# A change to a kernel

A Trainium2 kernel in raw Bass. Each change is traced through the code before it is run; then its result is given, and at the end why.

## The inputs

From the reference program:

~~~python
D_MODEL = 1024
BATCH = 1
SEQ = 256
DEPTH = 2
N_MIXERS = 2
N_A = (DEPTH + N_MIXERS - 1) // N_MIXERS
N_B = DEPTH // N_MIXERS
RWKV_HEAD = 64
RWKV_HEADS = D_MODEL // RWKV_HEAD
D_DECAY_LORA = max(32, int(round(1.8 * D_MODEL ** 0.5 / 32)) * 32)
D_AAA_LORA = max(32, int(round(1.8 * D_MODEL ** 0.5 / 32)) * 32)
D_MV_LORA = max(32, int(round(1.3 * D_MODEL ** 0.5 / 32)) * 32)
D_GATE_LORA = max(32, int(round(0.6 * D_MODEL ** 0.8 / 32)) * 32)
GN_EPS = RWKV_HEAD * 1e-5
ATT_HEADS = 16
ATT_HEAD_DIM = D_MODEL // ATT_HEADS
KV_LATENT = 128
IDX_HEADS = 8
IDX_DIM = 64
TOPK_MAX = 256
TOPK_DIV = 4
Q_BLOCK = 128
DSA_PROJ = ATT_HEADS * ATT_HEAD_DIM + KV_LATENT + IDX_HEADS * IDX_DIM + IDX_DIM + IDX_HEADS
REL_BUCKETS = 32
REL_MAX_DIST = 128
FFN_HIDDEN = -(-8 * D_MODEL // (3 * 256)) * 256
DEEPNORM_ALPHA = (2 * DEPTH) ** 0.25
DEEPNORM_BETA = (8 * DEPTH) ** -0.25
LN_EPS = 1e-5
DEPTH_2 = 4
N_MIXERS_2 = 3
N_FOX_LAYERS = (DEPTH_2 + 2) // 3
def setup_inputs(seed=0):
    out = dict(first_inputs(seed))
    for name, value in second_inputs(seed + 1).items():
        if name != "x":
            out[name + "_2"] = value
    return out
def setup_inputs(seed=0):
    import zlib
    import numpy as np
    out = dict(_drawn_inputs(seed))
    spreads = {}
    factors = {'rwkv_w1': 5.678,
     'rwkv_w2': 6.048,
     'rwkv_a1': 2.706,
     'rwkv_a2': 2.688,
     'rwkv_k_k': 5.525,
     'rwkv_k_a': 3.451,
     'rwkv_lnx_g': 4.338,
     'rwkv_lnx_b': 4.184,
     'dsa_kv_norm': 6.44,
     'fox_q_gain_2': 8.0,
     'fox_k_gain_2': 8.0,
     'gla_o_gain_2': 4.555,
     'gdn_o_gain_2': 5.702}
    for name, (base, spread) in spreads.items():
        noise = np.random.default_rng([zlib.crc32(name.encode()), seed]).standard_normal(out[name].shape)
        drawn = base * np.exp(spread * noise) if base else spread * noise
        out[name] = jnp.asarray(drawn.astype(out[name].dtype))
    for name, factor in factors.items():
        out[name] = (out[name] * factor).astype(out[name].dtype)
    return out
~~~

## The kernel

This version passes the check below. Parts that the changes do not touch are left out, as marked.

~~~python
from contextlib import ExitStack, contextmanager
import numpy as np
import concourse.bass as bass
from concourse import mybir
F32 = mybir.dt.float32
F32R = mybir.dt.float32r
U32 = mybir.dt.uint32
ALU = mybir.AluOpType
ACT = mybir.ActivationFunctionType
AX_X = mybir.AxisListType.X
P = 128
T = 256
NT = T // P
D = 1024
KD = D // P
COLS = 512
KG = 4
# ... lines 18 to 53 left out
    where, at = {}, 0
# ... lines 55 to 58 left out
class Core:
    def __init__(self, nc, a, ctx):
        self.nc, self.a, self.ctx = nc, a, ctx
        self.names = 0
        _, self.where = constants()
# ... lines 64 to 66 left out
        self.at = base
        self.x = self.fixed("x_res", [P, NT, D])
        self.con = self.fixed("con", [P, ncon])
        self.cols = self.fixed("cols", [P, 384])
# ... lines 71 to 74 left out
        self.s0 = self.at
# ... lines 76 to 80 left out
        self.s1 = self.hth_at
        self.s2 = top
        self.ps = ctx.enter_context(nc.psum_tensor("ps", [P, 8, COLS], F32))
# ... lines 84 to 87 left out
        self.direct = ctx.enter_context(nc.semaphore("w_raw_used"))
# ... lines 89 to 95 left out
    def fixed(self, name, shape, dt=F32):
# ... lines 97 to 100 left out
    def place(self, name, shape, offset, dt=F32):
        n = int(np.prod(shape[1:])) * 4
        assert offset + n <= 229344, (name, offset, n)
        self.names += 1
        return self.nc.alloc_sbuf_tensor_at(f"{name}_{self.names}", shape, dt, offset=offset)
# ... lines 106 to 112 left out
    def c(self, name, rows=P):
        at, w = self.where[name]
        return self.con[0:rows, at:at + w]
    def plan(self, name, w, blocks, direct=False):
        ktot = w.shape[0] // P
        job = []
        for cols in blocks:
            cols = cols if isinstance(cols, list) else [cols]
# ... lines 121 to 148 left out
    def issue_mod(self, sp, items):
        l, b = items[-1]
        self.issue(sp, self.mod[l, b][-1]["g"] + 1 + NRAW)
# ... lines 152 to 163 left out
        self.nc.vector.tensor_tensor(lo[:, s, 0:c["nk"], 0:c["width"]], self.raw[:, c["slot"], 0:c["nk"], 0:c["width"]],
                                     hi[:, s, 0:c["nk"], 0:c["width"]].bitcast(F32), ALU.subtract).then_inc(self.lo_done, 1)
    def keep_warm(self, n, bank=3, moving=None):
        moving = self.con[:, 0:COLS] if moving is None else moving
        for _ in range(n):
            self.nc.tensor.matmul(self.ps[:, bank, :], self.c("ident"), moving, start=True, stop=True)
# ... lines 170 to 208 left out
    def stage(self, name):
        nc = self.nc
        sems = {}
        def sem(what):
            if what not in sems:
                sems[what] = nc.alloc_semaphore(f"{name}_{what}", num=self.numbers.pop(0))
            return sems[what]
        with nc.Block() as block:
            yield block, sem
        if not self.at_end:
            numbers = [s.num for s in sems.values()]
            nc.clear_and_free_semaphores(list(sems.values()))
            self.numbers += self.cleared
            self.cleared = numbers
class Link:
    def __init__(self, eng, sem):
        self.eng, self.sem, self.n = eng, sem, 0
# ... lines 226 to 230 left out
    return ap.unsqueeze(len(ap.shape)).broadcast_to([*ap.shape, n])
def bc_out(ap, n):
    return ap.unsqueeze(1).broadcast_to([ap.shape[0], n, *ap.shape[1:]])
MU, NORM_W, COND = 0, 48, 80
# ... lines 235 to 245 stand in the diff
        if n >= 1:
            pe.wait_ge(sem("ada_part"), n)
        for c in core.mod[l, b]:
# ... lines 249 to 252 left out
                                          core.raw[:, c["slot"], j, :], start=(k < KG), stop=(k >= KG))
            r.then_inc(core.direct, 1)
    def pe_turn(self, pe, sem, n):
# ... lines 256 to 271 stand in the diff
        dve.wait_ge(sem("ada_turn"), len(self.items))
        n = 0
        while n < len(self.items):
# ... lines 275 to 279 left out
            core.nc.vector.scalar_tensor_tensor(core.modc[:, l, nb * b:nb * b + w], self.turned[:, nb * n:nb * n + w], one(b),
                                                core.cols[:, ADA_B + 48 * l + nb * b:ADA_B + 48 * l + nb * b + w],
                                                ALU.add, ALU.add).then_inc(sem("ada_cols"), 1)
            n = m
class AdaRows:
    def __init__(self, core, gate, columns, share, at):
        self.core, self.columns = core, columns
        self.items = [(gate, 2 * GT2), (gate, 2 * GT2 + 1)] + columns
        self.part = [core.gates[:, i * COLS:i * COLS + COLS] for i in range(2)]
        for _ in columns:
            self.part.append(core.place("ada_sum", [P, COLS], at)[:, :])
# ... lines 291 to 299 left out
        return sum(n for at, n in self.share.items() if at <= upto)
    def issue(self, sp, sem, upto):
        core = self.core
# ... lines 303 to 336 left out
    def turned(self, m):
        return self.core.ps[:, 7, 4 * m:4 * m + 4]
    def turn(self, pe, sem, lo, hi):
        for m in range(lo, hi):
# ... lines 341 to 344 left out
            r.then_inc(sem("ada_turn"), 1)
    def cols(self, dve, sem, lo, hi):
        core = self.core
        dve.wait_ge(sem("ada_turn"), hi)
        for m in range(lo, hi, 2):
            l, b = self.columns[m]
            one = 0.0 if b // 2 in (SH1, SH2) else 1.0
            core.nc.vector.scalar_tensor_tensor(core.modc[:, l, 4 * b:4 * b + 8], core.ps[:, 7, 4 * m:4 * m + 8], one,
                                                core.cols[:, ADA_B + 48 * l + 4 * b:ADA_B + 48 * l + 4 * b + 8],
                                                ALU.add, ALU.add).then_inc(sem("ada_cols"), 1)
def column(core, l, part):
    return core.modc[:, l, KD * part:KD * part + KD]
def stage_begin(core, items, h):
    nc, a, ps = core.nc, core.a, core.ps
    rows = core.place("rows", [P, 3, P], core.s0)
    cs = core.place("csig", [P, KD], core.s0 + 2048)
    crow = core.place("crow", [P, P], core.s0 + 2048 + 64)
    ada = Ada(core, core.s0 + 4096, items, 0, 1)
    scale, bias = column(core, 0, SC1), column(core, 0, SH1)
    rest = [c for l, b in items for c in core.mod[l, b]][-2]["g"]
    with core.stage("begin") as (block, sem):
        @block.sync
        def _(sp):
            def load(i, at, src):
                sp.dma_start(rows[at:at + src.shape[0], i, :], src).then_inc(sem("rows"), 16)
# ... lines 370 to 383 left out
        def _(pe):
            pe.wait_ge(sem("c"), 32)
            nc.tensor.transpose(ps[:, 3, 0:KD], crow[0:KD, :], core.c("ident", KD)[:, 0:KD]).then_inc(sem("c_turned"), 1)
            pe.wait_ge(sem("cond"), 1)
            ada.pe_sums(pe, sem, 0)
            pe.wait_ge(sem("ones"), 16)
            pe.wait_ge(sem("rows"), 16 * 6)
            for i, n in enumerate((80, P, 96)):
                r = nc.tensor.transpose(ps[:, 2, i * P:i * P + n], rows[0:n, i, :], core.c("ident", n)[:, 0:n])
            r.then_inc(sem("rows_turned"), 1)
            for n in range(1, len(items)):
                ada.pe_sums(pe, sem, n)
# ... lines 396 to 401 left out
                        r = nc.tensor.transpose(ps[:, 4 + b, j * T + t * P:j * T + t * P + P], core.x[:, t, k * P:k * P + P], core.c("ident"))
# ... lines 403 to 412 left out
                nc.scalar.copy(core.cols[:, i * P:i * P + n], ps[:, 2, i * P:i * P + n]).then_inc(sem("cols"), 1)
            for n in range(1, len(items)):
                ada.act_part(act, sem, n)
            act.wait_ge(sem("ada_cols"), 2)
# ... lines 417 to 427 left out
            dve.wait_ge(sem("cols"), 3)
            ada.dve_cols(dve, sem)
            dve.wait_ge(sem("ada_cols"), 2)
# ... lines 431 to 436 left out
class Splits:
    def __init__(self, core, names, ahead=None):
        self.core = core
# ... lines 440 to 444 left out
        core.rings = self.hi, self.lo
# ... lines 446 to 448 left out
        self.at = {c["g"]: n for n, c in enumerate(self.chunks)}
# ... lines 450 to 466 left out
class Turned:
    def __init__(self, core, split, src):
        self.core, self.split, self.src = core, split, src
        self.hi, self.lo = core.act_pair()
    def pe(self, pe, sem):
        nc, ps = self.core.nc, self.core.ps
# ... lines 473 to 476 left out
                    r = nc.tensor.transpose(ps[:, 4 + b, j * T + t * P:j * T + t * P + P], self.src[:, t, k * P:k * P + P], self.core.c("ident"))
# ... lines 478 to 497 left out
class Out:
    def __init__(self, core, tag, split, name, src, base=0, gate=None, tmp=None, sums=None):
        self.core, self.tag, self.split, self.src, self.base, self.gate, self.tmp, self.sums = core, tag, split, src, base, gate, tmp, sums
        self.job = core.jobs[name]
        self.e0, self.e1 = split.last(self.job[0]), split.last(self.job[1])
    def s(self, sem, what):
        return sem(f"{self.tag}_{what}")
    def bank(self, n, t):
        return 2 * ((self.base + n) % 2) + t
    def pe(self, pe, sem, between=None):
        core, s, y = self.core, self.split, self.src
# ... lines 509 to 513 left out
        elif self.gate:
            cols = column(core, *self.gate)
# ... lines 516 to 518 left out
                    r = core.nc.tensor.matmul(core.ps[:, 4 + h, j * P:j * P + P], cols[:, k:k + 1].broadcast_to([P, P]), core.c("ident"), start=True, stop=True)
# ... lines 520 to 538 left out
        core, nc = self.core, self.core.nc
# ... lines 540 to 553 left out
class Norm:
    def __init__(self, core, tag, out, name, at):
        self.core, self.tag, self.out, self.job, self.split = core, tag, out, core.jobs[name], out.split
# ... lines 557 to 571 left out
        core, nc, ps = self.core, self.core.nc, self.core.ps
# ... lines 573 to 575 left out
                r = nc.tensor.transpose(ps[:, 4 + 2 * t + h, j * P:j * P + P], src[:, t, k * P:k * P + P], core.c("ident"))
            r.then_inc(self.s(sem, "turn"), 1)
    def block(self, pe, sem, between):
        core, s = self.core, self.split
        core.mm_tiles(pe, self.job[0], s.hi, s.lo, self.hi, self.lo, lambda t: core.ps[:, self.out.bank(0, t), :], 2, None,
                      lambda t, k: pe.wait_ge(self.s(sem, "xlo"), 2 * t + k // 4), between)
    def bank(self, t, h, j):
        return self.core.ps[:, 4 + 2 * t + h, j * P:j * P + P]
    def scaled_high(self, act, sem, scale, t, h):
        act.wait_ge(self.s(sem, "turn"), 2 * t + h + 1)
# ... lines 586 to 620 left out
class Rms(Norm):
    def __init__(self, core, tag, out, name, scale, at):
        super().__init__(core, tag, out, name, at + 16384)
        self.scale = scale
        self.dump = core.place("squares", [P, NT, D], at + 8192)
# ... lines 626 to 662 left out
class LnRms(Norm):
    def __init__(self, core, tag, out, name, ln, scale, at, after):
        super().__init__(core, tag, out, name, at + 8192)
        self.ln, self.scale, self.after = ln, scale, after
        self.dump = core.place("squares", [P, NT, D], at)
        self.gb = core.place("ln_gb", [P, 2, D], self.mid)
# ... lines 669 to 718 left out
class Ln(Norm):
    def __init__(self, core, tag, out, name, ln, mod, at, after=None, sums=None):
        super().__init__(core, tag, out, name, at + 16384)
        self.ln, self.mod, self.after, self.sums = ln, mod, after, sums
# ... lines 723 to 736 left out
                    pe.wait_ge(sem("ada_cols"), 2)
# ... lines 738 to 750 left out
        act.wait_ge(self.s(sem, "turn"), 2 * t + h + 1)
# ... lines 752 to 777 left out
        nc, core = self.core.nc, self.core
        l, i = self.ln
        ml, sh, sc = self.mod
        at = KD * (2 * l + i)
# ... lines 782 to 795 left out
            dve.wait_ge(sem("ada_cols"), 2)
# ... lines 797 to 803 left out
        nc, core = self.core.nc, self.core
# ... lines 805 to 818 left out
    def __init__(self, core, norm, dst, side, scaled, silu=None):
        self.core, self.norm, self.dst, self.side, self.scaled, self.silu = core, norm, dst, side, scaled, silu
        self.split, self.job = norm.split, norm.job
# ... lines 822 to 824 left out
    def bank(self, n, t):
        return self.norm.out.bank(n, t)
    def pe(self, pe, sem):
        core, s, x = self.core, self.split, self.norm
# ... lines 829 to 840 left out
        at = 0
# ... lines 842 to 865 left out
    def __init__(self, core, norm, gh, gl, at):
        self.core, self.norm, self.hi, self.lo = core, norm, gh, gl
        self.split, self.job, self.nb = norm.split, norm.job, len(norm.job)
        self.act_s = core.place("ffn_s", [P, 2, NT, T], at)
        self.h_s = core.place("ffn_h", [P, 2, NT, T], at + 4096)
    def bank(self, n, t):
        return self.core.ps[:, self.norm.out.bank(n, t), :]
# ... lines 873 to 882 left out
        core, s, x = self.core, self.split, self.norm
# ... lines 884 to 895 left out
        nc, at = self.core.nc, self.split.first(self.job[0])
# ... lines 897 to 912 left out
        nc, at = self.core.nc, self.split.first(self.job[0])
# ... lines 914 to 934 left out
    def __init__(self, core, src, banks):
        self.core, self.src, self.banks = core, src, banks
        self.hi, self.lo = core.act_pair()
    def turn(self, pe, sem, t):
        core, nc, ps = self.core, self.core.nc, self.core.ps
# ... lines 940 to 942 left out
                r = nc.tensor.transpose(ps[:, self.banks[t] + h, j * P:j * P + P], self.src[:, t, k * P:k * P + P], core.c("ident"))
# ... lines 944 to 946 left out
    def bank(self, t, h):
        return self.core.ps[:, self.banks[t] + h, :].rearrange("p (k t) -> p k t", t=P)
# ... lines 949 to 956 left out
    def __init__(self, core, split, name, y):
        super().__init__(core, "y", split, name, y)
        self.list = [c for blk in self.job for c in blk]
    def bank(self, n, t):
        return 2 * (1 - t) + n % 2
    def part(self, pe, sem, m, t):
        core, s, c, y = self.core, self.split, self.list[m], self.src
# ... lines 964 to 973 left out
    def pe(self, pe, sem, between=None):
# ... lines 975 to 993 left out
def stage_seam(core, before, name, scale, at, dst, side, silu=None, ahead=None):
# ... lines 995 to 1010 left out
        def _(pe):
            if mixer is not None:
                mixer.pe(pe, sem, out)
            body.pe(pe, sem)
        @block.scalar
        def _(act):
            if mixer is not None:
                mixer.act(act, sem, split)
            body.act(act, sem)
        @block.vector
        def _(dve):
            if mixer is not None:
                mixer.dve(dve, sem, split)
            body.dve(dve, sem)
        @block.gpsimd
        def _(pool):
            if mixer is not None:
                mixer.pool(pool, sem)
            body.pool(pool, sem)
def stage_ffn(core, l, before, name, dst, side, scale=None, at=None, silu=None, ahead=None, bias=None):
    prev, y = before
    lead = core.s0 + 2 * 22528
# ... lines 1033 to 1043 left out
    sums = AdaRows(core, l, columns, share, gy + 8192)
# ... lines 1045 to 1083 left out
        def _(pe):
            body.pe(pe, sem)
        @block.scalar
        def _(act):
            body.act(act, sem)
        @block.vector
        def _(dve):
            body.dve(dve, sem)
        @block.gpsimd
        def _(pool):
            ln.pool(pool, sem)
            body.pool(pool, sem)
# ... lines 1096 to 1099 left out
    core.at_end = True
# ... lines 1101 to 1111 left out
        def _(pe):
            mixer.pe(pe, sem, out)
            out.pe(pe, sem)
        @block.scalar
        def _(act):
            mixer.act(act, sem, split)
            out.act(act, sem)
# ... lines 1119 to 1127 left out
    def __init__(self, core):
        o = core.s0
        self.r, self.k, self.v, self.lw, self.a, self.g = (
            core.place(n, [P, NT, D], o + 8192 * i) for i, n in enumerate(("r", "k", "v", "lw", "a", "g")))
        self.free = o + 6 * 8192
# ... lines 1133 to 1137 left out
    nc, a, ps = core.nc, core.a, core.ps
# ... lines 1139 to 1150 left out
    part = [slice(q * KG, q * KG + KG) for q in range(2)]
# ... lines 1152 to 1232 left out
def stage_rwkv_low(core, m, w, xs, low_w, key, at, free, later):
    nc, a, ps = core.nc, core.a, core.ps
# ... lines 1235 to 1249 left out
    with core.stage("rwkv_low") as (block, sem):
# ... lines 1251 to 1258 left out
            sp.dma_start(w["rows"][:, 2, :], a["rwkv_r_k"].rearrange("a h j -> a (h j)").broadcast_to([P, D])).then_inc(sem("r_k"), 16)
# ... lines 1260 to 1331 left out
        def _(pool):
            nc.gpsimd.tensor_tensor(st[:, 32:64], st[:, 32:64], core.c("mhalf")[:, 0:32], ALU.pow).then_inc(sem("rn"), 1)
        @block.vector
        def _(dve):
            link = Link(dve, sem("dve"))
# ... lines 1337 to 1352 left out
class MidMemory:
    def __init__(self, core, m, w):
        at, top = m.free, w["top"]
        self.gram = core.place("gram", [P, 2 * H64, 2 * P], at)
        at += 32768
        self.turned = core.place("turned", [P, 2 * NT, KD, 2, P], at)
# ... lines 1359 to 1371 left out
def stage_rwkv_mid(core, m, w, items):
    nc, ps = core.nc, core.ps
    mm = MidMemory(core, m, w)
    gram, turned, kgram, low, up, state = mm.gram, mm.turned, mm.kgram, mm.low, mm.up, mm.state
    Y, rows, bvg, gl = m.r, w["rows"], mm.bvg, m.g
    rhs = (m.a[:, 1, :], m.k[:, 1, :])
    ada = Ada(core, w["ada_at"], items, 6, 7)
    table = BiasTable(core)
    units = [(u // KD, u % KD) for u in range(NT * KD)]
# ... lines 1381 to 1390 left out
    with core.stage("rwkv_mid") as (block, sem):
# ... lines 1392 to 1395 left out
                sp.dma_start(rows[:, i, :], core.a[n].broadcast_to([P, D])).then_inc(sem("rows"), 16)
# ... lines 1397 to 1672 left out
        def _(dve):
# ... lines 1674 to 1694 left out
            for j in range(31):
                n, c = 31 - j, j + 1
                part = mm.tmp[:, 0:n * c].rearrange("p (r c) -> p r c", c=c)
# ... lines 1698 to 1788 left out
            ada.dve_cols(dve, sem)
# ... lines 1790 to 1803 left out
    def put(name, shape):
        nonlocal at
        w[name] = core.place(name, shape, at)
        at += -(-int(np.prod(shape[1:])) * 4 // 32) * 32
# ... lines 1808 to 1818 left out
AH = 16
LAT = 128
IH = 8
TOPK = 64
DSA_N = D + LAT + IH * 64 + 64 + IH
TAKEN = -3.0e38
ROW = 384
class BiasTable:
    def __init__(self, core):
        self.core = core
        self.u, self.relb = core.gates[0:AH, 0:ROW], core.gates[0:32, ROW:ROW + AH]
# ... lines 1830 to 1835 left out
    def act(self, act, sem):
        act.wait_ge(sem("u_mm"), 1)
        self.core.nc.scalar.copy(self.u, self.core.ps[0:AH, 7, 0:ROW]).then_inc(sem("u"), 1)
    def store(self, pool, sem):
# ... lines 1840 to 1843 left out
        gpsimd.dma_start(a["bias_rows"], a["bias_row"].unsqueeze(1).broadcast_to([AH, P, ROW])).then_inc(sem("row_copies"), 16)
# ... lines 1845 to 1848 left out
def pick(link, core, w, t):
# ... lines 1850 to 1857 left out
def score_sums(dve, link, core, w, t, ready):
    nk = P * (t + 1)
    for h in range(IH):
# ... lines 1861 to 1863 left out
        frm = w["relu"][:, slot, at:at + nk]
        link(core.nc.vector.scalar_tensor_tensor(w["score"][:, t, 0:nk], frm, w["wi"][:, t, h:h + 1], other, ALU.mult, ALU.add))
def dsa_sides(core, w, sums):
    nc, a, ps = core.nc, core.a, core.ps
    proj, st, ckv, kdup, kvn = w["proj"], w["st"], w["ckv"], w["kdup"], w["kvn"]
# ... lines 1869 to 1872 left out
            side[eng, n] = fn
        return add
    @on("sync", 0)
# ... lines 1876 to 1884 stand in the diff
        for t in range(NT):
            nc.scalar.activation(ckv[:, t, :], proj[:, t, c_kv:c_kv + LAT], ACT.Square, accum_out=st[:, t:t + 1]).then_inc(sem("ss"), 1)
    @on("dve", 0)
    def _(dve, sem):
        dve.wait_ge(sem("ss"), 2)
        nc.vector.tensor_scalar(st[:, 2:4], st[:, 0:2], 1.0 / LAT, RMS_EPS, ALU.mult, ALU.add).then_inc(sem("kms"), 1)
    @on("pool", 0)
    def _(pool, sem):
        pool.wait_ge(sem("kms"), 1)
        nc.gpsimd.tensor_tensor(st[:, 4:6], st[:, 2:4], core.c("mhalf")[:, 0:2], ALU.pow).then_inc(sem("krstd"), 1)
    @on("act", 1)
    def _(act, sem):
        act.wait_ge(sem("taken"), 2 * NT)
        for t in range(NT):
            for j in range(2):
                nc.scalar.copy(kdup[:, t, 64 * j:64 * j + 64], proj[:, t, c_ki:c_ki + 64]).then_inc(sem("kdup"), 1)
        for b, dst in enumerate((w["qit"][:, 0:2, :], w["qit"][:, 2:4, :], w["kc"][:, :, :])):
# ... lines 1902 to 1904 left out
        for b in range(2):
            nc.scalar.activation(w["relu"][:, b, :], ps[:, 4 + b, :], ACT.Relu).then_inc(sem("relu"), 1)
    @on("act", 2)
    def _(act, sem):
        for n, b in enumerate((6, 7, 4, 5)):
# ... lines 1910 to 1912 left out
            nc.scalar.activation(w["relu"][:, (n + 2) % 4, :], ps[:, b, :], ACT.Relu).then_inc(sem("relu"), 1)
    @on("dve", 1)
    def _(dve, sem):
        link = w["link"] = Link(dve, sem("dve"))
        dve.wait_ge(sem("taken"), 2 * NT)
        for t in range(NT):
            nc.vector.tensor_scalar(w["wi"][:, t, :], proj[:, t, c_wi:c_wi + IH], float(IH ** -0.5 * 64 ** -0.5), None,
# ... lines 1920 to 1922 left out
        for t in range(NT):
            nc.vector.scalar_tensor_tensor(ckv[:, t, :], proj[:, t, c_kv:c_kv + LAT], st[:, 4 + t:5 + t], kvn[:, :],
                                           ALU.mult, ALU.mult).then_inc(sem("ckv"), 1)
        sums.cols(dve, sem, 4, 6)
        dve.wait_ge(sem("wi"), NT)
        score_sums(dve, link, core, w, 0, lambda h: dve.wait_ge(sem("relu"), min(h + 1, 2)))
# ... lines 1929 to 1934 stand in the diff
            rows, at = slice(64 * (h % 2), 64 * (h % 2) + 64), (h - h0) // 2 * nk
            r = nc.tensor.matmul(ps[:, banks[h % 2], at:at + nk], w["qit"][rows, h // 2, t * P:t * P + P], w["kc"][rows, 0, 0:nk],
                                 start=True, stop=True)
# ... lines 1938 to 1940 left out
    def _(pe, sem):
        pe.wait_ge(sem("taken"), 2 * NT)
        sums.turn(pe, sem, 4, 6)
        for b in range(2):
            for j in range(2):
                for t in range(NT):
                    c0 = c_qi + (2 * b + j) * P
                    r = nc.tensor.transpose(ps[:, 4 + b, j * T + t * P:j * T + t * P + P], proj[:, t, c0:c0 + P], core.c("ident"))
            r.then_inc(sem("iturn"), 1)
        pe.wait_ge(sem("kdup"), 4)
        pe.wait_ge(sem("ckv"), 2)
        for j in range(2):
            for t in range(NT):
                r = nc.tensor.transpose(ps[:, 6, j * T + t * P:j * T + t * P + P], (kdup, ckv)[j][:, t, :], core.c("ident"))
        r.then_inc(sem("iturn"), 1)
    @on("pe", (2, 0, 1))
    def _(pe, sem):
        pe.wait_ge(sem("iout"), 3)
        scores(pe, sem, 0, (4, 5), 0)
    @on("pe", (2, 1, 0))
    def _(pe, sem):
        pe.wait_ge(sem("ada_cols"), 3)
        scores(pe, sem, 1, (6, 7), 0)
    @on("pe", (2, 1, 1))
    def _(pe, sem):
# ... lines 1966 to 2070 stand in the diff
            for n, (t, g) in enumerate(units):
# ... lines 2072 to 2077 stand in the diff
        def _(dve):
# ... lines 2079 to 2091 stand in the diff
                nc.vector.tensor_scalar(mx[:, 32 + 4 * n:36 + 4 * n], mx[:, 4 * n:4 * n + 4], -1.0, None, ALU.mult).then_inc(sem("nmax"), 1)
            def scaled(n):
                t, g = units[n]
                dve.wait_ge(sem("exp"), 4 * n + 4)
                nc.vector.reciprocal(sm[:, 32 + 4 * n:36 + 4 * n], sm[:, 4 * n:4 * n + 4]).then_inc(sem("rsum"), 1)
# ... lines 2097 to 2117 stand in the diff
            def exps(n):
                t, g = units[n]
                nk = P * (t + 1)
                act.wait_ge(sem("nmax"), n + 1)
                for j in range(4):
# ... lines 2123 to 2138 stand in the diff
    def put(name, shape):
        nonlocal at
        w[name] = core.place(name, shape, at)
        at += -(-int(np.prod(shape[1:])) * 4 // 32) * 32
    put("proj", [P, NT, DSA_N])
    put("o", [P, NT, D])
    put("bias", [P, AH, T])
    for name, shape in (("st", [P, 8]), ("wi", [P, NT, IH]), ("top", [P, NT, 8]), ("ckv", [P, NT, LAT]), ("kvn", [P, LAT]),
                        ("kc", [P, 2, T]), ("sel", [P, NT, T])):
        put(name, shape)
    lead = core.s0 + 2 * 22528
    assert at <= lead
    at = lead + 24832
    for name, shape in (("qit", [P, 4, T]), ("relu", [P, 4, COLS]), ("score", [P, NT, T]), ("work", [P, NT, T])):
        put(name, shape)
    w["kdup"] = core.place("kdup", [P, NT, P], lead + 24832 + 4096 + 3 * 2048)
# ... lines 2155 to 2174 stand in the diff
def fox_sides(core, w, i):
    nc, a, ps = core.nc, core.a, core.ps
    st, sq, gains, fb, lf, tmp = w["st"], w["sq"], w["gains"], w["fb"], w["lf"], w["tmp"]
    by_head = lambda x: x[:, :, :].rearrange("p i (h j) -> p (i h) j", j=P)
# ... lines 2179 to 2186 left out
    def _(sp, sem):
        sp.dma_start(w["grow"][0:1, :], a["fox_q_gain_2"][i:i + 1, :]).then_inc(sem("gain"), 16)
        sp.dma_start(w["grow"][1:2, :], a["fox_k_gain_2"][i:i + 1, :]).then_inc(sem("gain"), 16)
        sp.dma_start(fb[:, :], a["fox_b_f_2"][i:i + 1, :].broadcast_to([P, FH])).then_inc(sem("fb"), 16)
# ... lines 2191 to 2202 left out
    def _(act, sem):
        act.wait_ge(sem("f_abs"), 1)
        nc.scalar.activation(tmp[:, 1, :], tmp[:, 1, :], ACT.Exp, scale=-1.0).then_inc(sem("fe"), 1)
        act.wait_ge(sem("fe"), 1)
        nc.scalar.activation(tmp[:, 1, :], tmp[:, 1, :], ACT.Ln, bias=core.c("ones")[:, 0:1]).then_inc(sem("fe"), 1)
    @on("dve", 2)
    def _(dve, sem):
        dve.wait_ge(sem("fe"), 2)
        dve.wait_ge(sem("f"), 3)
        nc.vector.tensor_tensor(fl, tmp[:, 0, :], tmp[:, 1, :], ALU.subtract).then_inc(sem("lf"), 1)
    @on("pe", 2)
    def _(pe, sem):
        pe.wait_ge(sem("lf"), 1)
        pe.wait_ge(sem("ntri"), 2)
        nc.tensor.matmul(ps[0:FH, 6, 0:T], lf[:, 0, :], w["ntri"][:, :], start=True, stop=False)
        nc.tensor.matmul(ps[0:FH, 6, P:T], lf[:, 1, :], w["ntri"][:, 0:P], start=False, stop=True).then_inc(sem("ncum_mm"), 1)
    @on("act", 3)
    def _(act, sem):
        act.wait_ge(sem("ncum_mm"), 1)
        nc.scalar.copy(w["ncum"][0:FH, :], ps[0:FH, 6, 0:T]).then_inc(sem("ncum"), 1)
    @on("dve", 0)
    def _(dve, sem):
        nc.vector.tensor_copy(w["ntri"][:, 0:P], core.c("neg_tri")).then_inc(sem("ntri"), 1)
        nc.vector.memset(w["ntri"][:, P:T], -1.0).then_inc(sem("ntri"), 1)
    @on("pe", 1)
    def _(pe, sem):
        pe.wait_ge(sem("gain"), 32)
        nc.tensor.transpose(ps[:, 7, 0:2], w["grow"][0:2, :], core.c("ident", 2)[:, 0:2]).then_inc(sem("gt"), 1)
    def squares(s):
        def fn(act, sem):
            act.wait_ge(sem("taken"), NT * (2 * s + 3))
            if s == 0:
                act.wait_ge(sem("gt"), 1)
                nc.scalar.activation(gains[:, 0:1], ps[:, 7, 0:1], ACT.Copy, scale=float(P ** -0.5)).then_inc(sem("gains"), 1)
# ... lines 2237 to 2282 left out
    def turned(s):
# ... lines 2284 to 2298 left out
class FoxMix(Mixer):
    def __init__(self, core, w):
        self.core, self.w = core, w
        self.y = Tiles(core, w["o"], (0, 4))
        self.units = [(t, g) for t in range(NT) for g in range(2)]
    def bank(self, n):
        return (0, 1, 2, 0)[n]
# ... lines 2306 to 2310 left out
    def logits(self, pe, sem, n):
# ... lines 2312 to 2359 left out
    def act(self, act, sem, split):
        nc, lg, mx, sm = self.core.nc, self.w["lg"], self.w["mx"], self.w["sm"]
# ... lines 2362 to 2374 left out
    def moved(self, eng, copy, sem, n):
        t, pt = self.units[n][0], self.w["pt"]
# ... lines 2377 to 2381 left out
    def dve(self, dve, sem, split):
        nc, w = self.core.nc, self.w
        lg, mx, sm, o = w["lg"], w["mx"], w["sm"], w["o"]
# ... lines 2385 to 2393 left out
        def scaled(n):
# ... lines 2395 to 2399 left out
            cols = slice(g * COLS, g * COLS + COLS)
# ... lines 2401 to 2419 left out
def fox(core, layer, i, before):
    at = core.s0
    w = {}
    def put(name, shape):
        nonlocal at
        w[name] = core.place(name, shape, at)
        at += -(-int(np.prod(shape[1:])) * 4 // 32) * 32
    put("proj", [P, NT, FOX_N])
    proj, wide = w["proj"], in_width(FOX_N)
# ... lines 2429 to 2450 left out
LV = 256
GLA_N = 3 * D + 16
def gla_sides(core, w, i):
    nc, a, ps = core.nc, core.a, core.ps
    q, k, gl, la, tmp = w["q"], w["k"], w["gl"], w["la"], w["tmp"]
    ep, en, qt, kt, glt, up = w["ep"], w["en"], w["qt"], w["kt"], w["glt"], w["up"]
# ... lines 2457 to 2462 left out
    def _(sp, sem):
        sp.dma_start(w["rows"][:, :], a["gla_o_gain_2"][i:i + 1, :].broadcast_to([P, LV])).then_inc(sem("gain"), 16)
    @on("act", 6)
    def _(act, sem):
        act.wait_ge(sem("gain"), 16)
    @on("pool", 0)
    def _(pool, sem):
        nc.gpsimd.memset(up[0:32, :], 0.0).then_inc(sem("blank"), 1)
        pool.wait_ge(sem("blank"), 1)
        nc.gpsimd.dma_start(up[0:16, :], a["gla_w_gate_up_2"][i]).then_inc(sem("up"), 16)
        nc.gpsimd.dma_start(up[32:33, :], a["gla_b_gate_2"][i:i + 1, :]).then_inc(sem("up"), 16)
    @on("dve", 0)
    def _(dve, sem):
        nc.vector.memset(glt[0:32, :], 0.0).then_inc(sem("one"), 1)
        nc.vector.memset(glt[32:33, :], 1.0).then_inc(sem("one"), 1)
# ... lines 2478 to 2484 left out
    def _(act, sem):
        act.wait_ge(sem("glt_mm"), 1)
        act.wait_ge(sem("one"), 2)
        nc.scalar.copy(glt[0:16, :], ps[0:16, 4, 0:T]).then_inc(sem("glt"), 1)
# ... lines 2489 to 2511 left out
    def _(dve, sem):
        for t in range(NT):
            dve.wait_ge(sem("ln"), t + 1)
            nc.vector.scalar_tensor_tensor(la[:, t, :], ps[:, 5 + t, :], 0.0, tmp[:, t, :], ALU.min, ALU.subtract).then_inc(sem("la"), 1)
# ... lines 2516 to 2550 left out
    def _(act, sem):
        for b in range(LH):
            act.wait_ge(sem("qk_turn"), b + 1)
            nc.scalar.copy((qt, kt)[b // 2][:, 2 * (b % 2):2 * (b % 2) + 2, :], ps[:, 4 + b, :].rearrange("p (k t) -> p k t", t=T)).then_inc(sem("qk_out"), 1)
    return side
class GlaMix(Mixer):
    def __init__(self, core, w):
        self.core, self.w = core, w
        self.y = Tiles(core, w["o"], (0, 4))
# ... lines 2560 to 2604 left out
    def dve(self, dve, sem, split):
# ... lines 2606 to 2610 left out
        def scaled(t):
            dve.wait_ge(sem("rstd_o"), t + 1)
            dve.wait_ge(sem("gz"), t + 1)
            for c in range(2):
                for h in (2 * c, 2 * c + 1):
                    cols = slice(h * LV, h * LV + LV)
# ... lines 2617 to 2647 left out
def gla(core, layer, i, before):
    at = core.s0
    w = {}
    def put(name, shape):
        nonlocal at
        w[name] = core.place(name, shape, at)
        at += -(-int(np.prod(shape[1:])) * 4 // 32) * 32
    put("proj", [P, NT, GLA_N])
    put("o", [P, NT, D])
    proj, wide = w["proj"], in_width(GLA_N)
# ... lines 2658 to 2667 left out
    part = at
# ... lines 2669 to 2679 left out
GDN_N = CONV_N + VH * P + 2 * VH
CK = CONV_N // P
def gdn_sides(core, w, i):
# ... lines 2683 to 2695 left out
    def turned(act, sem, c):
# ... lines 2697 to 2913 left out
    def __init__(self, core, w, at):
        self.core, self.w, self.mm = core, w, GdnMemory(core, at)
        self.y = Tiles(core, w["o"], (0, 4))
# ... lines 2917 to 3293 left out
    def put(name, shape):
        nonlocal at
        w[name] = core.place(name, shape, at)
        at += -(-int(np.prod(shape[1:])) * 4 // 32) * 32
# ... lines 3298 to 3393 left out
~~~

## The check

Each version is built for the chip and then run in the instruction-level simulator with its race detector on. The run must end, and the outputs must be finite and agree with the reference within bounds. A version can fail by a data race, a semaphore race, a deadlock, NaN or inf, wrong values, a read of memory that it has not written, or a refusal by the build. The simulator fills memory that was never written with NaN and refuses most reads of bytes that still belong to an earlier tile.

## Change 1, to the kernel above

~~~diff
--- before.py
+++ after.py
@@ -235,11 +235,12 @@
 CONV, LN_G, LN_B, ADA_B = 128, 192, 224, 256
 SH1, SC1, GT1, SH2, SC2, GT2 = range(6)
 class Ada:
-    def __init__(self, core, at, items, sums, turn, turn_at=0):
-        self.core, self.items = core, items
+    def __init__(self, core, at, items, sums, turn, turn_at=0, depth=2):
+        self.core, self.items, self.depth = core, items, depth
         self.sums = core.ps[:, sums, :]
         self.turned = core.ps[:, turn, turn_at:turn_at + 4 * len(items)]
-        self.part = [core.place("ada_part", [P, COLS], at + 2048 * i) for i in range(min(2, len(items)))]
+        spots = at if isinstance(at, list) else [at + 2048 * i for i in range(depth)]
+        self.part = [core.place("ada_part", [P, COLS], spot) for spot in spots[0:len(items)]]
     def pe_sums(self, pe, sem, n):
         core = self.core
         l, b = self.items[n]
@@ -256,16 +257,16 @@
         core = self.core
         pe.wait_ge(sem("ada_part"), n + 1)
         for j in range(COLS // P):
-            r = core.nc.tensor.matmul(self.turned[:, 4 * n + j:4 * n + j + 1], self.part[n % 2][:, j * P:j * P + P],
+            r = core.nc.tensor.matmul(self.turned[:, 4 * n + j:4 * n + j + 1], self.part[n % self.depth][:, j * P:j * P + P],
                                       core.c("ones")[:, 0:1], start=True, stop=True)
         r.then_inc(sem("ada_turn"), 1)
     def act_part(self, act, sem, n):
         core = self.core
         l, b = self.items[n]
         act.wait_ge(core.direct, core.mod[l, b][-1]["idx"] + 1)
-        if n >= 2:
-            act.wait_ge(sem("ada_turn"), n - 1)
-        core.nc.scalar.copy(self.part[n % 2][:, :], self.sums).then_inc(sem("ada_part"), 1)
+        if n >= self.depth:
+            act.wait_ge(sem("ada_turn"), n - self.depth + 1)
+        core.nc.scalar.copy(self.part[n % self.depth][:, :], self.sums).then_inc(sem("ada_part"), 1)
     def dve_cols(self, dve, sem):
         core, nb = self.core, COLS // P
         one = lambda b: 0.0 if b // 2 in (SH1, SH2) else 1.0
@@ -1876,9 +1877,11 @@
     def _(sp, sem):
         sp.dma_start(kvn[:, :], a["dsa_kv_norm"].broadcast_to([P, LAT])).then_inc(sem("kvn"), 16)
         sp.dma_start(w["uk"][:, :, :], a["dsa_w_uk"][0].rearrange("(k two) d c -> (two d) k c", two=2)).then_inc(sem("uk"), 16)
+        sp.dma_start(w["uv"][:, :, :], a["dsa_w_uv"][0].rearrange("h c d -> c h d")).then_inc(sem("uv"), 16)
     @on("sync", 1)
     def _(sp, sem):
         sp.wait_ge(sem("uk"), 16)
+        sp.wait_ge(sem("uv"), 16)
     @on("act", 0)
     def _(act, sem):
         act.wait_ge(sem("taken"), NT)
@@ -1929,6 +1932,7 @@
     @on("dve", 2)
     def _(dve, sem):
         pick(w["link"], core, w, 0)
+        score_sums(dve, w["link"], core, w, 1, lambda h: dve.wait_ge(sem("relu"), 3 + h % 2 + h // 4 * 2))
     def scores(pe, sem, t, banks, h0):
         nk, n = P * (t + 1), 8 // (t + 1)
         for h in range(h0, h0 + n):
@@ -1966,105 +1970,101 @@
         pe.wait_ge(sem("relu"), 2)
         scores(pe, sem, 1, (4, 5), 4)
     return side
-def stage_dsa_select(core, w, items):
+def stage_dsa_attend(core, w, items):
     nc, a, ps = core.nc, core.a, core.ps
-    ada = Ada(core, w["ada_at"], items, 0, 1)
-    with core.stage("dsa_select") as (block, sem):
+    proj, qt, kh, vh, uk, uv, ukt, kc = w["proj"], w["qt"], w["kh"], w["vh"], w["uk"], w["uv"], w["ukt"], w["kc"]
+    lg, bm, mx, sm, pt, o = w["lg"], w["bm"], w["mx"], w["sm"], w["pt"], w["o"]
+    units = [(t, g) for t in range(NT) for g in range(4)]
+    ada = Ada(core, w["ada_at"], items, 5, 7, T, len(items))
+    k_banks = (7, 4, 6, 7)
+    bank = lambda n, j: 2 * (n % 2) + j % 2
+    cols = lambda j, nk: slice(j // 2 * T, j // 2 * T + nk)
+    out = lambda n: ps[:, 7 - n % 2, 0:T]
+    with core.stage("dsa_attend") as (block, sem):
         @block.sync
         def _(sp):
-            sp.dma_start(w["uv"][:, :, :], a["dsa_w_uv"][0].rearrange("h c d -> c h d")).then_inc(sem("uv"), 16)
             core.issue_mod(sp, items)
-            sp.wait_ge(sem("uv"), 16)
-        @block.tensor
-        def _(pe):
+        def heads_in(pe):
+            for b in range(2):
+                for j in range(4):
+                    r = nc.tensor.transpose(ps[:, (4, 6)[b], j * P:j * P + P], uk[:, 4 * b + j, :], core.c("ident"))
+                r.then_inc(sem("uk_turn"), 1)
             for b in range(KD // 2):
                 for j in range(2):
                     for t in range(NT):
                         k = 2 * b + j
-                        r = nc.tensor.transpose(ps[:, b, j * T + t * P:j * T + t * P + P], w["proj"][:, t, k * P:k * P + P], core.c("ident"))
-                r.then_inc(sem("turn"), 1)
-            for h in range(AH):
-                rows = slice(64 * (h % 2), 64 * (h % 2) + 64)
-                if h % 4 == 0:
-                    pe.wait_ge(sem("qt"), h // 4 + 1)
-                if h >= 4:
-                    pe.wait_ge(sem("ql"), h - 3)
-                nc.tensor.matmul(ps[:, 4 + h % 4, 0:T], w["uk"][rows, h // 2, :], w["qt"][rows, h // 2, :],
-                                 start=True, stop=True).then_inc(sem("ql_mm"), 1)
-            for n in range(len(items)):
-                ada.pe_sums(pe, sem, n)
-                if n:
-                    ada.pe_turn(pe, sem, n - 1)
-            ada.pe_turn(pe, sem, len(items) - 1)
-        @block.scalar
-        def _(act):
+                        r = nc.tensor.transpose(ps[:, b, j * T + t * P:j * T + t * P + P], proj[:, t, k * P:k * P + P], core.c("ident"))
+                r.then_inc(sem("q_turn"), 1)
+        def keys(pe):
             for b in range(KD // 2):
-                act.wait_ge(sem("turn"), b + 1)
-                nc.scalar.activation(w["qt"][:, 2 * b:2 * b + 2, :], ps[:, b, :].rearrange("p (k t) -> p k t", t=T), ACT.Copy,
-                                     scale=64 ** -0.5).then_inc(sem("qt"), 1)
-            for h in range(AH):
-                act.wait_ge(sem("ql_mm"), h + 1)
-                nc.scalar.copy(w["ql"][:, h, :], ps[:, 4 + h % 4, 0:T]).then_inc(sem("ql"), 1)
-            for n in range(len(items)):
-                ada.act_part(act, sem, n)
-        @block.vector
-        def _(dve):
-            link = Link(dve, sem("dve"))
-            score_sums(dve, link, core, w, 1, lambda h: None)
-            pick(link, core, w, 1)
-            ada.dve_cols(dve, sem)
-def stage_dsa_attend(core, w, items):
-    nc, ps = core.nc, core.ps
-    lg, bm, mx, sm, pt, ol, o = w["lg"], w["bm"], w["mx"], w["sm"], w["pt"], w["ol"], w["o"]
-    units = [(t, g) for t in range(NT) for g in range(4)]
-    ada = Ada(core, w["ada_at"], items, 5, 7, T)
-    with core.stage("dsa_attend") as (block, sem):
-        @block.sync
-        def _(sp):
-            core.issue_mod(sp, items)
+                pe.wait_ge(sem("ukt"), b // 2 + 1 if b < 2 else 2)
+                if b == 1:
+                    pe.wait_ge(sem("ukt"), 1)
+                if b == 3:
+                    pe.wait_ge(sem("kh"), 1)
+                for j in range(2):
+                    r = nc.tensor.matmul(ps[:, k_banks[b], j * T:j * T + T], ukt[:, 2 * b + j, :], kc[:, 1, :], start=True, stop=True)
+                r.then_inc(sem("k_mm"), 1)
+        def values_in(pe):
+            for b in range(4):
+                pe.wait_ge(sem("qt"), b + 1)
+                t, c = b // 2, b % 2
+                nc.tensor.matmul(ps[:, b, :], kc[:, 1, t * P:t * P + P], uv[:, 8 * c:8 * c + 8, :].rearrange("p h d -> p (h d)"),
+                                 start=True, stop=True).then_inc(sem("v_mm"), 1)
         def logits(pe, n):
             t, g = units[n]
             nk = P * (t + 1)
+            if n < 2:
+                pe.wait_ge(sem("vh"), 2 * n + 2)
+                pe.wait_ge(sem("kh"), 4)
+            else:
+                pe.wait_ge(sem("max"), 4 * (n - 1))
             for j in range(4):
-                if n >= 2:
-                    pe.wait_ge(sem("max"), 4 * (n - 1))
-                r = nc.tensor.matmul(ps[:, 2 * (n % 2) + j // 2, (j % 2) * T:(j % 2) * T + nk],
-                                     w["ql"][:, 4 * g + j, t * P:t * P + P], w["kc"][:, 1, 0:nk], start=True, stop=True)
-            r.then_inc(sem("logits"), 1)
+                rows, h = slice(64 * (j % 2), 64 * (j % 2) + 64), 4 * g + j
+                r = nc.tensor.matmul(ps[:, bank(n, j), cols(j, nk)], qt[rows, h // 2, t * P:t * P + P], kh[rows, h // 2, 0:nk],
+                                     start=True, stop=True)
+                if j >= 2:
+                    r.then_inc(sem("logits"), 1)
         def values(pe, n):
             t, g = units[n]
-            pe.wait_ge(sem("ol"), n + 1)
-            if n:
-                pe.wait_ge(sem("o"), n)
-            if n in (1, 3):
-                ada.pe_turn(pe, sem, n // 2)
+            pe.wait_ge(sem("pt"), n + 1)
+            if n >= 2:
+                pe.wait_ge(sem("o"), n - 1)
+            if n == 4:
+                pe.wait_ge(sem("ada_cols"), 2)
             for j in range(4):
-                r = nc.tensor.matmul(ps[:, 7, j * 64:j * 64 + 64], ol[:, j, :], w["uv"][:, 4 * g + j, :], start=True, stop=True)
+                for b in range(t + 1):
+                    r = nc.tensor.matmul(out(n)[:, j * 64:j * 64 + 64], pt[:, n % 2, b, j, :], vh[:, b, (4 * g + j) * 64:(4 * g + j) * 64 + 64],
+                                         start=(b == 0), stop=(b == t))
             r.then_inc(sem("o_mm"), 1)
         @block.tensor
         def _(pe):
+            ada.pe_sums(pe, sem, 0)
+            heads_in(pe)
+            keys(pe)
+            ada.pe_sums(pe, sem, 1)
+            values_in(pe)
             logits(pe, 0)
             for n, (t, g) in enumerate(units):
                 if n + 1 < len(units):
                     logits(pe, n + 1)
                 if n in (0, 2):
-                    ada.pe_sums(pe, sem, n // 2)
+                    ada.pe_sums(pe, sem, 2 + n // 2)
                 pe.wait_ge(sem("exp"), 4 * (n + 1))
                 if n:
                     pe.wait_ge(sem("pt"), n)
                 if n == 4:
-                    pe.wait_ge(sem("ada_part"), 2)
+                    pe.wait_ge(sem("ada_part"), len(items))
                 for b in range(t + 1):
                     for j in range(4):
                         r = nc.tensor.transpose(ps[:, 4 + b, j * P:j * P + P], lg[:, n % 2, j, b * P:b * P + P], core.c("ident"))
                 r.then_inc(sem("turn"), 1)
                 if n:
                     values(pe, n - 1)
-                pe.wait_ge(sem("pt"), n + 1)
-                for b in range(t + 1):
-                    r = nc.tensor.matmul(ps[:, 6, :], w["ckv"][:, b, :], pt[:, b, :, :].rearrange("p h t -> p (h t)"),
-                                         start=(b == 0), stop=(b == t))
-                r.then_inc(sem("ol_mm"), 1)
+                if n == 4:
+                    pe.wait_ge(sem("o"), 3)
+                    for i in range(len(items)):
+                        ada.pe_turn(pe, sem, i)
             values(pe, len(units) - 1)
         @block.gpsimd
         def _(pool):
@@ -2072,6 +2072,8 @@
                 nk = P * (t + 1)
                 if n >= 2:
                     pool.wait_ge(sem("max"), 4 * (n - 1))
+                if n == 4:
+                    pool.wait_ge(sem("dve"), TOPK // 8 * 2 + 2)
                 nc.gpsimd.tensor_tensor(bm[:, n % 2, :, 0:nk], w["bias"][:, 4 * g:4 * g + 4, T - nk:T],
                                         bc_out(w["sel"][:, t, 0:nk], 4), ALU.add).then_inc(sem("bm"), 1)
         @block.vector
@@ -2079,13 +2081,12 @@
             def top(n):
                 t, g = units[n]
                 nk = P * (t + 1)
-                dve.wait_ge(sem("logits"), n + 1)
+                dve.wait_ge(sem("logits"), 2 * n + 2)
                 dve.wait_ge(sem("bm"), n + 1)
                 if n >= 2:
                     dve.wait_ge(sem("turn"), n - 1)
                 for j in range(4):
-                    nc.vector.tensor_tensor_reduce(out=lg[:, n % 2, j, 0:nk],
-                                                   in0=ps[:, 2 * (n % 2) + j // 2, (j % 2) * T:(j % 2) * T + nk],
+                    nc.vector.tensor_tensor_reduce(out=lg[:, n % 2, j, 0:nk], in0=ps[:, bank(n, j), cols(j, nk)],
                                                    in1=bm[:, n % 2, j, 0:nk], scale=1.0, scalar=-3.0e38,
                                                    op0=ALU.add, op1=ALU.max, accum_out=mx[:, 4 * n + j:4 * n + j + 1]).then_inc(sem("max"), 1)
                 dve.wait_ge(sem("max"), 4 * n + 4)
@@ -2097,21 +2098,22 @@
                 dve.wait_ge(sem("o_mm"), n + 1)
                 dve.wait_ge(sem("rsum"), n + 1)
                 nc.vector.tensor_tensor(o[:, t, 4 * g * 64:4 * g * 64 + 4 * 64].rearrange("p (h d) -> p h d", d=64),
-                                        ps[:, 7, 0:4 * 64].rearrange("p (h d) -> p h d", d=64),
+                                        out(n).rearrange("p (h d) -> p h d", d=64),
                                         bc_in(sm[:, 32 + 4 * n:36 + 4 * n], 64), ALU.mult).then_inc(sem("o"), 1)
+            link = Link(dve, sem("dve"))
+            pick(link, core, w, 1)
             top(0)
             for n, (t, g) in enumerate(units):
                 if n + 1 < len(units):
                     top(n + 1)
                 dve.wait_ge(sem("turn"), n + 1)
-                if n:
-                    dve.wait_ge(sem("ol_mm"), n)
-                nc.vector.tensor_copy(pt[:, 0:t + 1, :, :].rearrange("p b h t -> p b (h t)"), ps[:, 4:5 + t, :]).then_inc(sem("pt"), 1)
-                if n == 4:
-                    dve.wait_ge(sem("o_mm"), n)
-                    ada.dve_cols(dve, sem)
+                if n >= 2:
+                    dve.wait_ge(sem("o_mm"), n - 1)
+                nc.vector.tensor_copy(pt[:, n % 2, 0:t + 1, :, :].rearrange("p b h t -> p b (h t)"), ps[:, 4:5 + t, :]).then_inc(sem("pt"), 1)
                 if n:
                     scaled(n - 1)
+                if n == 4:
+                    ada.dve_cols(dve, sem)
             scaled(len(units) - 1)
         @block.scalar
         def _(act):
@@ -2123,16 +2125,27 @@
                     nc.scalar.activation(lg[:, n % 2, j, 0:nk], lg[:, n % 2, j, 0:nk], ACT.Exp,
                                          bias=mx[:, 32 + 4 * n + j:33 + 4 * n + j],
                                          accum_out=sm[:, 4 * n + j:4 * n + j + 1]).then_inc(sem("exp"), 1)
+            ada.act_part(act, sem, 0)
+            for b in range(2):
+                act.wait_ge(sem("uk_turn"), b + 1)
+                nc.scalar.copy(ukt[:, 4 * b:4 * b + 4, :].rearrange("p k d -> p (k d)"), ps[:, (4, 6)[b], :]).then_inc(sem("ukt"), 1)
+            for b in range(KD // 2):
+                act.wait_ge(sem("q_turn"), b + 1)
+                nc.scalar.activation(qt[:, 2 * b:2 * b + 2, :], ps[:, b, :].rearrange("p (k t) -> p k t", t=T), ACT.Copy,
+                                     scale=64 ** -0.5).then_inc(sem("qt"), 1)
+            for b in range(KD // 2):
+                act.wait_ge(sem("k_mm"), b + 1)
+                nc.scalar.copy(kh[:, 2 * b:2 * b + 2, :], ps[:, k_banks[b], :].rearrange("p (k t) -> p k t", t=T)).then_inc(sem("kh"), 1)
+            ada.act_part(act, sem, 1)
+            for b in range(4):
+                act.wait_ge(sem("v_mm"), b + 1)
+                nc.scalar.copy(vh[:, b // 2, b % 2 * COLS:b % 2 * COLS + COLS], ps[:, b, :]).then_inc(sem("vh"), 1)
             exps(0)
             for n in range(len(units)):
                 if n + 1 < len(units):
                     exps(n + 1)
                 if n in (0, 2):
-                    ada.act_part(act, sem, n // 2)
-                act.wait_ge(sem("ol_mm"), n + 1)
-                if n:
-                    act.wait_ge(sem("o_mm"), n)
-                nc.scalar.copy(ol[:, :, :].rearrange("p h t -> p (h t)"), ps[:, 6, :]).then_inc(sem("ol"), 1)
+                    ada.act_part(act, sem, 2 + n // 2)
 def dsa(core, later, before):
     at = core.s0
     w = {}
@@ -2155,20 +2168,26 @@
     at = lead + 24832 + 8192 + 12288
     put("uk", [P, KD, LAT])
     assert at <= core.s1
+    w["uv"] = core.place("uv", [P, AH, 64], core.s0 + NT * DSA_N * 4)
     stage_ffn(core, 0, before, "dsa_in", lambda b, t: w["proj"][:, t, DSA_COLS[b][0]:sum(DSA_COLS[b])], lambda sums: dsa_sides(core, w, sums),
               bias=w["bias"])
-    put("uv", [P, AH, 64])
-    w["ada_at"] = at
-    assert at + 4096 <= core.s2
-    w["qt"], w["ql"] = core.place("qt", [P, KD, T], lead), core.place("ql", [P, AH, T], lead + 8192)
-    stage_dsa_select(core, w, later[0:2])
-    part = at
-    w["ada_at"] = core.s0
-    at = part
-    for name, shape in (("lg", [P, 2, 4, T]), ("bm", [P, 2, 4, T]), ("mx", [P, 64]), ("sm", [P, 64]), ("pt", [P, NT, 4, P]),
-                        ("ol", [P, 4, P])):
-        put(name, shape)
-    stage_dsa_attend(core, w, later[2:])
+    for n, name in enumerate(("qt", "kh")):
+        w[name] = core.place(name, [P, KD, T], lead + 8192 * n)
+    w["vh"] = core.place("vh", [P, NT, D], lead + 16384)
+    at = lead + 24832
+    put("ukt", [P, KD, P])
+    put("lg", [P, 2, 4, T])
+    assert at <= lead + 24832 + 12288
+    at = lead + 24832 + 16384
+    put("mx", [P, 64])
+    put("sm", [P, 64])
+    w["ada_at"] = [at, core.s0, core.s0 + 2048, core.s0 + 4096]
+    assert at + 2048 <= lead + 24832 + 20480
+    at = core.s1
+    put("bm", [P, 2, 4, T])
+    put("pt", [P, 2, NT, 4, P])
+    assert at <= core.s1 + 16384
+    stage_dsa_attend(core, w, later)
     return "dsa_out", w["o"]
 FH = 8
 FOX_N = 4 * D + FH
~~~

### Trace

1. The hunks, in order.
 - `Ada`: gains `depth`; `at` may be a list; `part` is indexed `n % self.depth`; `act_part` waits `ada_turn >= n - depth + 1`.
 - `dsa_sides`: the `uv` load moves into sync side 0, its wait into sync side 1; dve side 2 gains `score_sums` for t=1.
 - `stage_dsa_select` goes; `stage_dsa_attend` takes over its transposes, builds per-head keys `kh` and values `vh`, and uses banks 0-7, with `out(n)` in banks 7 and 6.
 - Pool gains a `dve` wait; DVE gains `pick` for t=1; ACT gains the evacuations.
 - `dsa`: new placements for `uv`, `qt`, `kh`, `vh`, `ukt`, `lg`, `mx`, `sm`, `bm`, `pt`, `ada_at`.

2. `Ada`. With the default depth 2, `spots[0:len(items)]` gives min(2, len) tiles, and the wait is `n - 1` as before. With depth 4 and four list entries, no reuse wait runs. `later[0:2]` plus `later[2:]` formerly ran as two stages; attend did n in (0, 2), so two items there and four in all. `pe_sums(n)` waits `ada_part >= n`, which protects the sums in bank 5.

3. `uv` bytes. It sits at s0 + 2·DSA_N·4. DSA_N = 1024+128+512+64+8 = 1736, so 13888 bytes, the address of `o` (put directly after `proj`; 13888 = 434·32). `uv` is 16·64·4 = 4096 bytes. Thus `uv` aliases o[:, 0, :]. The first write of `o` is `scaled(0)`, after `o_mm >= 1`. That is in PE order behind `logits(0)`, whose `vh >= 2` and later `vh >= 4` in logits(1) follow `v_mm` 4, the last reader of `uv`. Closed. Could `uv` overlay live bytes during the ffn stage? The old code wrote `uv` elsewhere; here the load is issued at sync side 0 alongside `kvn` and `uk`. `o` itself is written only in attend, while `proj` next to it is written by this stage. Whether an earlier phase of stage_ffn reads s0+13888 rests on when side 0 runs, in lines left out; `kvn` lies in the same lower area, past `bias`, and is loaded at the same point.

4. `score_sums` for t=1 in dve side 2. Which `relu` slot does head h read? The slot lines are left out. Increments: act side 1 gives relu 1, 2; side 2 gives 3..6 for n=0..3 over banks (6,7,4,5), slots 2,3,0,1. For t=1 n=4 heads per scores call: h 0..3 go to banks 6,7 (h%2), h 4..7 to 4,5. The wait 3 + h%2 + h//4·2 gives h=0:3, 1:4, 2:3, 3:4, 4:5, 5:6. That matches. Slots 0,1 are overwritten by n=2,3 while t=0 sums may still read them: the guard would be in lines 1910-1912, and it existed before, since act side 2 is unchanged. Deadlock: PE (2,1,1) waits relu 2, met by side 1. DVE side 2 runs `pick(0)` first and then sums; relu 5, 6 depend on PE and ACT, not on a later DVE side. `sem("dve")` is one stage's semaphore under `w["link"]`, so the chain continues.

5. `pick(1)` in attend. `Link(dve, sem("dve"))` is new, count 0. It reads `score` and writes `work`, `top` and `sel`. Score t=1 was finished in the earlier stage, whose Block ended. Where are `score` and `work`? lead+24832: qit 4096, relu 8192, score 2048 at +12288, work 2048 at +14336, ending +16384. `uk` is at lead+24832+8192+12288 = +20480, 4096 bytes, ending +24576. `kdup` at +10240 lies inside relu's last slot. The new `ukt` is [P, 8, 128] = 4096 at +0; `lg` is [P,2,4,256] = 8192 at +4096, ending +12288, so the assert holds with equality and `score` is spared. `mx` at +16384 and `sm` take 512 bytes to +16896, then one ada tile of 2048 to +18944, below +20480. `qt` at lead 8192, `kh` to 16384, `vh` to 24576 ≤ 24832. None overlaps a live tile. Items 1..3 of `ada_at` are at s0, s0+2048, s0+4096, the start of `proj`.

6. Question: are the `proj` bytes dead when `act_part(1)` writes s0? proj[:, 0, 0:512] is read by the q transposes. ACT does `act_part(1)` after `k_mm >= 4`; PE issued those matmuls after all q transposes. The Trainium skill's tensor-engine page says matmuls complete in program order, so the reads are finished. Spans: s0..6144 lies within the first 6944 bytes, proj t=0. Closed.

7. Prologue banks. `pe_sums(0)` uses bank 5. uk transposes go to banks 4, 6; q to banks 0-3. `keys`: b=0 to bank 7, waits ukt 1; b=1 to bank 4, waits `b // 2 + 1 if b < 2` = 1; bank 4's reader is ukt copy 0, done. Heads: ukt[:, 0:4] come from copy 0, which serves b=0,1. b=2 to bank 6 waits ukt 2; b=3 to bank 7 waits kh 1, so the bank 7 copy is done. k_banks (7,4,6,7) agree. The transpose of uk [128, (k), 128]: uk[(two d), k, c] becomes c on partitions, two·d on the free side; matmul lhsT ukt[c, (two d)], rhs kc[:,1,:] [c, T] gives [(two d), T] = per-head keys. kc slot 1 is the turned ckv, since kdup,ckv is the order. qt rows 64·(h%2), slot h//2 match.
 - Does the q transpose of banks 0-3 have earlier users? A previous Block ended.
 - `values_in`: b waits qt b+1 before overwriting bank b. lhsT is kc latent [c, tokens of t], rhs uv [c, 512] gives v[token, hd], N=512 in one bank. vh[:, t, c·512...] written at b//2, b%2. Match.
 - `act_part(1)` precedes the vh copies and waits direct for item 1; PE runs `pe_sums(1)` after keys, waiting `ada_part >= 1`, done at ACT's first step. No cycle.

8. Logits. bank(n,j) = 2(n%2)+j%2, columns j//2·256. n=0: banks 0,1; wait vh 2, kh 4. n=1: banks 2,3; vh 4. Different row groups j%2 write different banks, which respects the row-tile rule. j=2 and j=3 each increment `logits`, so 2n+2. Each bank's last matmul increments, and both must have arrived. n≥2 waits max 4(n-1), the end of top(n-2), same banks. Start=True on the second column half clears only bits. values(0) reads vh[:,0,...], guaranteed by vh 4 in logits(1).

9. Main-loop banks. turns go to banks 4 and 5; bank 5 sums use `pe_sums(2)` at n=0 and `(3)` at n=2, t=0 turns use bank 4 only. Bank 4's last reader was kh copy 1, closed by kh 4. n=4 waits `ada_part >= 4`. ACT: act_part(3) at loop n=2 after exps(3). exps(3) needs nmax, top(3), logits(3); logits(3) is issued by PE before pe_sums(3). No cycle. pe_sums also fills raw ring slots: SP's `issue_mod` over all four items waits on direct uses, earlier stages' ring arrangement unchanged.
 - values(n): out bank 7 for even n, 6 for odd. values(0) into bank 7: last reader kh copy 3, closed by kh 4. values n≥2 waits o n-1, that is scaled(n-2). Good.
 - Ada turned: bank 7 columns 256:272, written at n=4 after values(3) with o ≥ 3. Bank 7 users: scaled(2), done at o 3; values(4) comes at PE n=5 and waits ada_cols 2. DVE scaled(3) reads bank 6 at n=4, then dve_cols reads bank 7. PE writes bank 7 ada, waits, dve_cols waits ada_turn 4. How many `ada_cols` increments? The loop merges consecutive items; with four items the printed wait 2 needs at least two groups. The merge condition is left out. After wait 2, is more than two possible? b runs of one layer merge by neighbours; the old two calls gave one or two each.

10. `o >= 3` at PE n=4: DVE does scaled(2) at iteration 3, before it needs turn 5. Top(4) at iteration 3 needs logits 4, issued at PE n=3, and bm 5. Pool n=4 waits dve TOPK//8·2+2 = 18. Pick's link count per call is unseen: 8 rounds of max and match_replace, then sel operations; 18 equals 16+2. An earlier `link` stage made no such wait. The old select needed none. Also pool n<4 reads sel t=0 only.

11. pt: two slots, DVE write at n≥2 waits o_mm n-1, values(n-2) finished. PE bank 4/5 rewrite waits pt n. lg reuse: top(n) waits turn n-1. bm/pt at s1: 8192 + 8192 = 16384, the assert equal. Is s1 up to 16384 free? s1 = hth_at, the ffn's turned area, dead after that Block; the next stage's ahead loads are left out. mx columns 4n+j ≤ 31 and 32+. sm likewise.

12. Weighing. Every traced overlay has a wait. The riskiest access is the ada write over `proj`, closed by `act.wait_ge(sem("k_mm"), b + 1)`. Residual doubts are the unseen merge against `pe.wait_ge(sem("ada_cols"), 2)`, the pick count of 18, and the early `uv` load. No printed line fails, so the forecast is a pass.

Verdict before the run: it passes the check (chance of passing: 70 in 100).

### Result

The version passed the check. It also gave the right result on a Trainium2 chip.

## Why change 1 passed

A near version failed with a data race:

~~~text
RaceCondition: Single-core race (core 0)
WRITE(ada_part_110_5067) without proper synchronization with prior op READ(proj_55_2346) which is PE instruction #2253, but this WRITE is only synchronized with PE instructions through #2242.
Prior Instruction I-5112 :  PE Matmult out=[dt.float32@ps_set+256:[[4096, 128], [1, 128]]] in=[dt.float32@con_50_set:[[2724, 128], [1, 128]], dt.float32@proj_55_2346_set+128:[[3472, 128], [1, 128]]] start_tensor_calc=True stop_tensor_calc=True is_transpose=True tile_size=(128, 128) tile_position=(0, 0) 
[cut]
~~~

From that version to this one:

~~~diff
--- before.py
+++ after.py
@@ -240,5 +240,6 @@
         self.sums = core.ps[:, sums, :]
         self.turned = core.ps[:, turn, turn_at:turn_at + 4 * len(items)]
-        self.part = [core.place("ada_part", [P, COLS], at + 2048 * i) for i in range(min(depth, len(items)))]
+        spots = at if isinstance(at, list) else [at + 2048 * i for i in range(depth)]
+        self.part = [core.place("ada_part", [P, COLS], spot) for spot in spots[0:len(items)]]
     def pe_sums(self, pe, sem, n):
         core = self.core
@@ -1975,5 +1976,5 @@
     lg, bm, mx, sm, pt, o = w["lg"], w["bm"], w["mx"], w["sm"], w["pt"], w["o"]
     units = [(t, g) for t in range(NT) for g in range(4)]
-    ada = Ada(core, core.s0, items, 5, 7, T, len(items))
+    ada = Ada(core, w["ada_at"], items, 5, 7, T, len(items))
     k_banks = (7, 4, 6, 7)
     bank = lambda n, j: 2 * (n % 2) + j % 2
@@ -2181,4 +2182,6 @@
     put("mx", [P, 64])
     put("sm", [P, 64])
+    w["ada_at"] = [at, core.s0, core.s0 + 2048, core.s0 + 4096]
+    assert at + 2048 <= lead + 24832 + 20480
     at = core.s1
     put("bm", [P, 2, 4, T])
~~~

The riskiest reuse is laying the `ada_part` tiles over `proj` while its query columns still await transposing. `act_part(0)` is ACT's first work in the stage and waits only on `core.direct`, which the sums matmuls increment ahead of every query transpose.

`w["ada_at"] = [at, core.s0, core.s0 + 2048, core.s0 + 4096]` puts that first tile after `sm`. Only tiles 1 to 3 cover `proj`. `act_part(1)` comes after ACT's loop on `act.wait_ge(sem("q_turn"), b + 1)` has reached 4, so all 16 query transposes have been read; the `k_mm` waits add to that. Tiles 2 and 3 are written later still.

The near version passed `core.s0`, so tile 0 lay over `proj` columns 0 to 511 of t=0. The message shows a read at `proj_55_2346_set+128` into `ps_set+256`, which is k=1, t=0. Of the four tiles, only tile 0 holds element 128. The write was ordered through PE #2242; eight `uk` transposes and three query ones bring the count to #2253, fitting a wait that saw only `pe_sums(0)`.

The deciding rule is the detector's, stated in the message: a write must be synchronized with earlier reads of its bytes. The waits come from the code.

The trace in hindsight. The forecast was right. Step 6 decided it, with step 5: tile 0 ends 18944 bytes past `lead + 24832`, below `uk` at 20480, and tiles 1 to 3 end at 6144, inside the 6944 bytes of t=0. Step 6 closed on `k_mm`; `q_turn` at 4 already orders the reads.

One clause of step 9 is false: `pe_sums` does not fill raw ring slots. Its matmuls read `core.raw[:, c["slot"], j, :]`, and their increment of `core.direct`, the semaphore named `w_raw_used`, marks the slots as used. The forecast does not rest on it.

Steps 3, 4, 9, 10 and 11 rested partly on left-out lines: when side 0 runs, the `relu` slots, the `ada_cols` merge, the count inside `pick`, and what `s1` holds. The passing run settles these doubts for the simulator, and the chip's right result agrees.

To carry over. When a change lays several scratch tiles over an operand still being read, check the first write of each tile against the last read of those bytes, since the earliest tile may be written before the waits that protect the later ones.
